# A change to a kernel

A Trainium2 kernel in Tile. Each change is traced through the code before it is run; then its result is given, and at the end why.

## The inputs

From the reference program:

~~~python
D_MODEL = 1024
BATCH = 1
SEQ = 256
DEPTH = 1
GRID_W = 64
CTX_LEN = 256
N_MOD = 6
EPS = 1e-6
HGRN_HEADS = 8
HGRN_DK = 128
HGRN_DV = 128
HGRN_W = HGRN_HEADS * HGRN_DK
HGRN_CHUNK = 64
ATT_HEADS = 8
ATT_KV_HEADS = 2
ATT_GROUPS = ATT_HEADS // ATT_KV_HEADS
HEAD_DIM = 128
ATT_W = ATT_HEADS * HEAD_DIM
KV_W = ATT_KV_HEADS * HEAD_DIM
ROPE_AXIS_DIM = HEAD_DIM // 2
ROPE_THETA = 10000.0
Q_BLOCK = 128
N_BRANCH = 2
N_EXPERTS = 32
TOP_K = 4
D_EXPERT = 1024
SWIGLU_LIMIT = 7.0
SWIGLU_ALPHA = 1.702
IN_SIZES = (HGRN_W, HGRN_W, HGRN_W, HGRN_W, HGRN_W, ATT_W, KV_W, KV_W, D_MODEL, D_MODEL)
IN_COLS = sum(IN_SIZES)
kernel_name = "hybrid_hgrn2_gqa_moe_dit_layer"
_drawn_inputs = setup_inputs
def setup_inputs(seed: int = 0) -> dict:
    key = jax.random.key(seed)
    ks = jax.random.split(key, 24)
    f32 = jnp.float32
    D = D_MODEL
    def nrm(k, shape, scale):
        return jax.random.normal(k, shape, f32) * scale
    return {
        "x": nrm(ks[0], (BATCH, SEQ, D), 1.0),
        "c": nrm(ks[1], (BATCH, D), 1.0),
        "ctx": nrm(ks[2], (BATCH, CTX_LEN, D), 1.0),
        "c_ctx": nrm(ks[3], (D,), 1.0),
        "w_mod": nrm(ks[4], (DEPTH, D, N_MOD * D), 0.5 * D ** -0.5),
        "b_mod": nrm(ks[5], (DEPTH, N_MOD * D), 0.02),
        "norm_g": 1.0 + nrm(ks[6], (DEPTH, 4, D), 0.05),
        "w_in": nrm(ks[7], (DEPTH, D, IN_COLS), D ** -0.5),
        "hgrn_lb": nrm(ks[8], (2, DEPTH + 1, HGRN_W), 0.1) + jnp.arange(DEPTH + 1, dtype=f32)[None, :, None],
        "hgrn_norm_g": 1.0 + nrm(ks[9], (DEPTH, HGRN_DV), 0.05),
        "qk_norm_g": 1.0 + nrm(ks[10], (DEPTH, 2, HEAD_DIM), 0.05),
        "w_branch": nrm(ks[11], (DEPTH, N_BRANCH, HGRN_W, D), HGRN_W ** -0.5),
        "w_out": nrm(ks[12], (DEPTH, D, D), D ** -0.5),
        "router_w": nrm(ks[13], (DEPTH, D, N_EXPERTS), D ** -0.5),
        "router_b": nrm(ks[14], (DEPTH, N_EXPERTS), 0.01),
        "w_up": nrm(ks[15], (DEPTH, N_EXPERTS, D, 2 * D_EXPERT), D ** -0.5),
        "b_up": nrm(ks[16], (DEPTH, N_EXPERTS, 2 * D_EXPERT), 0.02),
        "w_down": nrm(ks[17], (DEPTH, N_EXPERTS, D_EXPERT, D), D_EXPERT ** -0.5),
        "b_down": nrm(ks[18], (DEPTH, N_EXPERTS, D), 0.02),
    }
def setup_inputs(seed=0):
    import zlib
    import numpy as np
    out = dict(_drawn_inputs(seed))
    spreads = {}
    factors = {'qk_norm_g': 4.889, 'router_b': 2.841, 'b_up': 8.0, 'b_down': 8.0}
    for name, (base, spread) in spreads.items():
        noise = np.random.default_rng([zlib.crc32(name.encode()), seed]).standard_normal(out[name].shape)
        drawn = base * np.exp(spread * noise) if base else spread * noise
        out[name] = __import__('jax').numpy.asarray(drawn.astype(out[name].dtype))
    for name, factor in factors.items():
        out[name] = (out[name] * factor).astype(out[name].dtype)
    return out
~~~

## The kernel

This version passes the check below. Parts that the changes do not touch are left out, as marked.

~~~python
import itertools
import numpy as np
import concourse.bass as bass
import concourse.tile as tile
from concourse import bass_utils, mybir
from concourse.bass import ds
from concourse.masks import make_identity
from concourse._compat import with_exitstack
F32 = mybir.dt.float32
F32R = mybir.dt.float32r
BF16 = mybir.dt.bfloat16
I32 = mybir.dt.int32
U8 = mybir.dt.uint8
AF = mybir.ActivationFunctionType
ALU = mybir.AluOpType
AX = mybir.AxisListType
PSUM = bass.MemoryType.PSUM
DRAM = bass.MemoryType.DRAM
P = 128
D = 1024
KT = 8
T = 256
EPS = 1e-6
NE = 32
CAP = 64
NPAIR = NE // 2
def view(ap, dims, offset=0):
    a = ap[:] if not isinstance(ap, bass.AP) else ap
    return bass.AP(a.tensor, a.offset + offset, [a.ap[0]] + [list(d) for d in dims])
@with_exitstack
def hybrid_layer(ctx, tc, x, c, ctx_in, c_ctx, w_mod, b_mod, norm_g, w_in, hgrn_lb, hgrn_norm_g,
# ... lines 32 to 35 left out
    cp = ctx.enter_context(tc.tile_pool(name="cp", bufs=1))
    dp = ctx.enter_context(tc.tile_pool(name="dp", bufs=1, space=DRAM))
    ident = cp.tile([P, P], F32, name="ident")
    make_identity(nc, ident)
    ones = cp.tile([P, P], F32, name="ones")
    dve.memset(ones, 1.0)
    epsc = cp.tile([P, 1], F32, name="epsc")
    dve.memset(epsc, EPS)
    masks = cp.tile([P, 5, 32], U8, name="masks")
    xt = cp.tile([P, 2, D], F32, name="xt")
    mod = cp.tile([P, 2, 48], F32, name="mod")
    bT = cp.tile([P, 48], F32, name="bT")
    gT = cp.tile([P, 32], F32, name="gT")
    csT = cp.tile([P, KT, 32], F32, name="csT")
    lb = cp.tile([P, 2, 8], F32, name="lb")
    omlb = cp.tile([P, 2, 8], F32, name="omlb")
    hg = cp.tile([P, 1], F32, name="hg")
    aff0 = cp.tile([P, 2, 8], F32, name="aff0")
    aff2 = cp.tile([P, 8], F32, name="aff2")
    rw = cp.tile([P, KT, NE], F32, name="rw")
    rbias = cp.tile([P, NE], F32, name="rbias")
    comb = cp.tile([P, 2, NE], F32, name="comb")
    posb = cp.tile([P, 2, NE], F32, name="posb")
    iota = cp.tile([P, CAP], F32, name="iota")
    combT = cp.tile([NE, T], F32, name="combT")
    cnt_i = cp.tile([P, 8], I32, name="cnt_i")
    bu3 = cp.tile([96, 2048], BF16, name="bu3")
    sel3 = cp.tile([96, NE], BF16, name="sel3")
    scr = dp.tile([NE, T], F32, name="scr")
    cscr = dp.tile([NE, 1], I32, name="cscr")
    lp = tc.alloc_tile_pool(name="lp", bufs=1)
    ip = tc.alloc_tile_pool(name="ip", bufs=1)
    ps = tc.alloc_tile_pool(name="ps", bufs=1, space=PSUM)
    def mmps(name):
        return ps.tile([P, 512], F32, tag="mm", bufs=4, name=name)
    def hgps(name):
        return ps.tile([P, 512], F32, tag="hg", bufs=2, name=name)
    def trps(name):
        return ps.tile([P, 512], F32, tag="tr", bufs=2, name=name)
    def raw_tile(name):
        return ip.tile([P, 2048], F32, tag="raw", bufs=3, name=name)
    ac = tc.alloc_tile_pool(name="ac", bufs=1, side="right")
    xp = tc.alloc_tile_pool(name="xp", bufs=1, side="right")
    crow = xp.tile([16, P], F32, name="crow")
    nc.sync.dma_start(crow[0:8], c.rearrange("b (k p) -> (b k) p", p=P))
    nc.sync.dma_start(crow[8:16], c_ctx.rearrange("(k p) -> k p", p=P))
    small = xp.tile([16, P], F32, name="small")
    nc.scalar.dma_start(small, b_mod[:, 0:2048].rearrange("l (k p) -> (l k) p", p=P))
    small_g = xp.tile([8, P], F32, name="small_g")
    nc.scalar.dma_start(small_g, norm_g[:, 0].rearrange("l (k p) -> (l k) p", p=P))
    small_2 = xp.tile([28, 256], F32, name="small_2")
    nc.scalar.dma_start(small_2[0:16], b_mod[:, 2048:6144].rearrange("l (k p) -> (l k) p", p=256))
    nc.scalar.dma_start(small_2[16:28], norm_g[:, 1:4].rearrange("l n (k p) -> (l n k) p", p=256))
    small_l = xp.tile([32, P], F32, name="small_l")
    nc.scalar.dma_start(small_l, hgrn_lb.rearrange("d l (k p) -> (d l k) p", p=P))
    xn = xp.tile([P, 4, D], F32, tag="xn", name="xn")
    xnT = xp.tile([P, KT, 512], F32, name="xnT")
    nc.sync.dma_start(xt, x.rearrange("b (t p) d -> p (b t) d", p=P))
    nc.sync.dma_start(xn[:, 2:4], ctx_in.rearrange("b (t p) d -> p (b t) d", p=P))
    def preload(func, nm):
        d = cp.tile([P, 1], F32, tag="dummy", bufs=2, name="d" + nm)
        tc.keep_in_program_order(act.activation(d, epsc, func))
    preload(AF.Sigmoid, "s0")
    csig = xp.tile([16, P], F32, name="csig")
# ... lines 100 to 114 left out
    lraw = xp.tile([P, 2, 2, 8], F32, name="lraw")
    dve.tensor_copy(lraw, t0[:, 192:224].rearrange("p (d l k) -> p d l k", d=2, l=2))
    def pairs(ap, k):
        return view(ap, [[2, P]], k // 2 * 256 + k % 2)
    def mod_columns(pm, f, rows, dims, start, nm):
        nb = f // P
        mr = lp.tile([P, 512], F32, tag="lt", bufs=2, name="mr" + nm)
        act.copy(mr[:, 0:f], pm[:, 0:f])
        pt = trps("pmt" + nm)
        for b in range(nb):
            src = mr[:, b * P:(b + 1) * P] if start < 16 else pairs(mr[:], b)
            pe.transpose(pt[:, b * P:(b + 1) * P], src, ident)
        for r in range(rows):
            md = [[dims[0], 2], [dims[1], 2], [1, nb]]
            dve.tensor_tensor(view(mod, md, r * 48 + start), view(pt, [[64, 2], [32, 2], [P, nb]], r),
                              view(bT, md, start), op=ALU.add)
    def mod_first(hv):
        pm = trps(f"pm0{hv}")
        wv = w_mod[0, :, 0:2048].rearrange("(q k p) (i f) -> p q k i f", k=2, p=P, i=2)
        for q in range(4):
            if q % 2 == 0:
                wq = lp.tile([P, 2, 2, 2, 512], F32, tag=("oh", "oa")[q // 2], name=f"wm0{hv}{q}")
# ... lines 137 to 143 left out
        mod_columns(pm, 256, 2, (8, 2), 4 * hv, f"0{hv}")
    def mod_steps(ch, acc):
        for k in range(KT):
            wr = raw_tile(f"wm{ch}_{k}")
# ... lines 148 to 159 left out
    def row_bcast(dst, psum, m, g, nm):
        col = lp.tile([P, 8], F32, tag="rbc", name="rbc" + nm)
        dve.tensor_mul(col, m, g)
        for hf in range(2):
            dg = lp.tile([P, 4, P], F32, tag="lt", bufs=2, name=f"rbd{nm}{hf}")
            dve.tensor_tensor(dg, view(ident, [[0, 4], [1, P]]), view(col, [[1, 4], [0, P]], 4 * hf), op=ALU.mult)
            pb = psum(f"rbp{nm}{hf}")
            pe.matmul(pb, ones, dg.rearrange("p a b -> p (a b)"), start=True, stop=True)
            c0 = 0
            for d in dst:
                w = min(d.shape[1], 512)
                for c in range(c0, c0 + d.shape[1], w):
                    if c // 512 == hf:
                        act.copy(d[:, c - c0:c - c0 + w].rearrange("q (j p i) -> q j i p", p=P, i=2),
                                 pb[:, c % 512:c % 512 + w].rearrange("q (j i p) -> q j i p", p=P, i=2))
                c0 += d.shape[1]
    def rstd_of(dst, ssq, n):
        act.activation(dst, ssq, AF.Sqrt, bias=epsc[:, 0:1], scale=1.0 / n)
        dve.reciprocal(dst, dst)
    def slab(src, nm, wr=None):
        wr = raw_tile("w" + nm) if wr is None else wr
        nc.sync.dma_start(wr.rearrange("p (k f) -> p k f", k=KT), src.rearrange("(k p) f -> p k f", p=P))
        def half(hf):
            hl = ip.tile([P, 2, 4, 256], F32R, tag="hl", bufs=2, name=f"hl{nm}{hf}")
            hi, lo = hl[:, 0], hl[:, 1]
            split(hi, lo, wr[:, hf * 1024:(hf + 1) * 1024].rearrange("p (k f) -> p k f", k=4))
            return hi, lo
        return half
    def split(hi, lo, src):
        act.copy(hi, src)
        dve.tensor_sub(lo, src, hi)
    def halves(t):
        return [t[:, 0:4], t[:, 4:8]]
    def mm3(o, a, b, k, opens, closes):
        i = pe.matmul(o, a[0], b[0], start=k == 0 and opens, stop=False)
        if k == 0 and not opens:
            tc.keep_in_program_order(i)
        pe.matmul(o, a[0], b[1], start=False, stop=False)
        pe.matmul(o, a[1], b[0], start=False, stop=k == KT - 1 and closes)
    def chan_major(sl, mh, ml, n, outs, hfs=(0, 1)):
        for hf in hfs:
            hi, lo = sl(hf)
            for cc in range(2):
                for kk in range(4):
                    k = hf * 4 + kk
                    wh, wl = hi[:, kk, cc * P:(cc + 1) * P], lo[:, kk, cc * P:(cc + 1) * P]
                    mm3(outs[cc], (wh, wl), (mh[hf][:, kk, 0:n], ml[hf][:, kk, 0:n]), k,
                        cc == 0 or n == 512, cc == 1 or n == 512)
    def tok_major(sl, mh, ml, tts, outs, hfs=(0, 1), closes=False):
        for hf in hfs:
            hi, lo = sl(hf)
            for i, tt in enumerate(tts):
                for kk in range(4):
                    k = hf * 4 + kk
                    th, tl = mh[hf][:, kk, tt * P:(tt + 1) * P], ml[hf][:, kk, tt * P:(tt + 1) * P]
                    mm3(outs[i], (th, tl), (hi[:, kk], lo[:, kk]), k, i % 2 == 0, i % 2 == 1 or closes)
    ssq = xp.tile([P, 4], F32, name="ssq")
    rs0 = xp.tile([P, 4], F32, name="rs0")
    for tt in range(4):
# ... lines 219 to 224 left out
        for tt in range(4):
            pe.transpose(pt[:, tt * P:(tt + 1) * P], xn[:, tt, k * P:(k + 1) * P], ident)
        act.copy(xnT[:, k], pt)
    uhl = [ip.tile([P, 2, 4, 512], F32R, tag="u", bufs=2, name=n) for n in ("uh", "ul")]
    uh, ul = [[t[:, hv] for hv in range(2)] for t in uhl]
    wi = w_in[0]
    def modulated(hv):
        ks_ = slice(4 * hv, 4 * hv + 4)
        for r in range(2):
            dve.scalar_tensor_tensor(aff0[:, r, ks_], mod[:, r, 8 + 4 * hv:12 + 4 * hv], 1.0, gT[:, ks_],
                                     op0=ALU.add, op1=ALU.mult)
        for k in range(4 * hv, 4 * hv + 4):
            for r in range(2):
                sl = xnT[:, k, r * 256:(r + 1) * 256]
                act.activation(sl, sl, AF.Identity, bias=mod[:, r, k:k + 1], scale=aff0[:, r, k:k + 1])
            dve.tensor_copy(uh[hv][:, k % 4], xnT[:, k])
            dve.tensor_sub(ul[hv][:, k % 4], xnT[:, k], uh[hv][:, k % 4])
    def part(sl, hf):
        hl = sl(hf)
        return lambda h: hl if h == hf else sl(h)
    def both(sl):
        hl = [sl(hf) for hf in range(2)]
        return lambda h: hl[h]
# ... lines 248 to 251 left out
    sl_i = slab(wi[:, 1024:1280], "i0", xp.tile([P, 4, D], F32, tag="xn", name="wi0").rearrange("p a b -> p (a b)")[:, 0:2048])
# ... lines 253 to 265 left out
    ropec = xp.tile([P, 2, P], F32, name="ropec")
    ropes = xp.tile([P, 2, P], F32, name="ropes")
    nc.sync.dma_start(ropec, rope_c.rearrange("(t p) d -> p t d", p=P))
    nc.sync.dma_start(ropes, rope_s.rearrange("(t p) d -> p t d", p=P))
    qkg = ac.tile([P, 2, P], F32, name="qkg")
    nc.sync.dma_start(qkg, qk_norm_g.rearrange("l a d -> (l a) d").partition_broadcast(P))
    rcs = []
    for i in range(2):
        cg = ac.tile([P, 2, P], F32, name=f"cg{i}")
        sg_ = ac.tile([P, 2, P], F32, name=f"sgr{i}")
# ... lines 276 to 283 left out
    lmax = xp.tile([P, 2, 8], F32, name="lmax")
# ... lines 285 to 287 left out
    lexp = xp.tile([P, 2, 2, 8], F32, name="lexp")
# ... lines 289 to 293 left out
    mrow = xp.tile([P, 32], I32, name="mrow")
    pool.iota(mrow, [[1, 32]], base=0, channel_multiplier=0)
    mcol = xp.tile([P, 32], I32, name="mcol")
# ... lines 297 to 299 left out
    mrf = xp.tile([P, 32], F32, name="mrf")
    dve.tensor_copy(mrf, mrow)
    mge = xp.tile([P, 2, 32], F32, name="mge")
# ... lines 303 to 306 left out
    ioti = xp.tile([P, CAP], I32, name="ioti")
# ... lines 308 to 310 left out
    mod1 = mod_steps(1, lp.tile([P, 2048], F32, tag="yh", name="macc1"))
    ohb = lp.tile([P, 2, KT, T], F32R, tag="oh", name="ohb")
    ohh, ohl = ohb[:, 0], ohb[:, 1]
    hp_ = tc.alloc_tile_pool(name="hp", bufs=1, side="right", reuse_waits="tile")
    L = 2 * T
    def hgrn_pair(pr_, qT, gsl, fl3, fc, vt):
        kek = lp.tile([P, 4096], F32, tag="oa", name=f"ke{pr_}")
# ... lines 318 to 343 left out
        st = hp_.tile([P, 4, P], F32, tag="st", name=f"st{pr_}")
        act.activation(st.rearrange("p a b -> p (a b)"), pst, AF.Copy, scale=-1.0)
        ks = hp_.tile([P, 2, L], F32, tag="ks", name=f"ks{pr_}")
        dve.tensor_scalar(ks, fl3[:, 0:2], -1.0, 1.0, op0=ALU.mult, op1=ALU.add)
        kd = hp_.tile([P, L], F32, tag="kd", name=f"kd{pr_}")
        dve.tensor_add(kd, ks[:, 0], ks[:, 1])
        qp = hp_.tile([P, 2, L], F32, tag="qp", name=f"qp{pr_}")
        dve.tensor_tensor(qp, view(qT, [[0, 2], [1, L]]), fl3[:, 1:3], op=ALU.mult)
        am = hp_.tile([P, 2, 2, T], F32, tag="am", name=f"am{pr_}")
        ad = hp_.tile([P, 4, 32], F32, tag="ad", name=f"ad{pr_}")
        pd = hgps(f"pd{pr_}")
        for tt in range(4):
# ... lines 356 to 360 left out
        for l in range(8):
# ... lines 362 to 403 left out
            if l < 7:
                tn = hp_.tile([P, 3, nb], F32, tag=f"tn{l}", name=f"tn{pr_}_{l}")
# ... lines 406 to 420 left out
        rs = ks[:, 1]
# ... lines 422 to 428 left out
    def up_bias(q):
        cs = slice(q * 512, (q + 1) * 512)
        bf_ = lp.tile([P, 512], F32, tag="lt", bufs=2, name=f"bf{q}")[0:NE]
        nc.scalar.dma_start(bf_, b_up[0, :, cs])
        for i in range(3):
            dve.tensor_copy(bu3[32 * i:32 * i + 32, cs], bf_)
            if i < 2:
                dve.tensor_sub(bf_, bf_, bu3[32 * i:32 * i + 32, cs])
    for pr_ in range(4):
        c0 = pr_ * 256
        for _ in range((0, 1, 1, 1)[pr_]):
            next(mod1)
        fl3 = hp_.tile([P, 3, L], F32, tag="fl3", name=f"fl3_{pr_}")
        fc = hp_.tile([P, 2, L], F32, tag="fc", name=f"fc_{pr_}")
        for d in range(2):
# ... lines 444 to 449 left out
            for cc in range(2):
                h = 2 * pr_ + cc
                sg = hp_.tile([P, 512], F32, tag="sg", bufs=2, name=f"sg{h}{d}")
# ... lines 453 to 458 left out
        for _ in range((0, 1, 1, 0)[pr_]):
# ... lines 460 to 466 left out
        vt = hp_.tile([P, 4, 256], F32, tag="vt", bufs=2, name=f"vt{pr_}")
# ... lines 468 to 470 left out
        for _ in range((0, 1, 1, 1)[pr_]):
# ... lines 472 to 474 left out
        qT = hp_.tile([P, 2, T], F32, tag="qT", name=f"qT{pr_}")
        act.copy(qT.rearrange("p a b -> p (a b)"), pq)
        sl = slab(wi[:, 4096 + c0:4096 + c0 + 256], f"g{pr_}")
        pg = mmps(f"pg{pr_}")
        chan_major(sl, uh, ul, T, [pg[:, 0:T], pg[:, T:512]])
        gsl = hp_.tile([P, 2, T], F32, tag="gsl", name=f"gsl{pr_}")
# ... lines 481 to 484 left out
    vah = ac.tile([P, 4, 256], F32R, name="vah")
    val = ac.tile([P, 4, 256], F32R, name="val")
    khT = ac.tile([P, 2, 512], F32R, name="khT")
    klT = ac.tile([P, 2, 512], F32R, name="klT")
    kss = ac.tile([P, 4, 2], F32, name="kss")
    qss = ac.tile([P, 2, 8], F32, name="qss")
    junk = ac.tile([P, P], F32, name="junk")
    def rope(dst, src, tab, tt, tmp):
        cg, sg_ = tab
        n = dst.shape[1]
        dve.tensor_tensor(dst, src, view(cg, [[0, n], [1, P]], tt * P), op=ALU.mult)
        for b in range(2):
            sb = src.rearrange("p n (a b f) -> p n a b f", a=2, b=2)
            tb = tmp.rearrange("p n (a b f) -> p n a b f", a=2, b=2)
            s5 = sg_.rearrange("p t (a b f) -> p t a b f", a=2, b=2)
            f0 = s5[:, tt, :, b]
            f0 = bass.AP(f0.tensor, f0.offset, [f0.ap[0], [0, n], f0.ap[1], f0.ap[2]])
            dve.tensor_tensor(tb[:, :, :, b], sb[:, :, :, 1 - b], f0, op=ALU.mult)
        dve.tensor_add(dst, dst, tmp)
# ... lines 504 to 506 left out
    for tt in range(4):
# ... lines 508 to 511 left out
        kr = ac.tile([P, 2, P], F32, tag="kr", bufs=2, name=f"kr{tt}")
        if tt < 2:
            tmp = ac.tile([P, 2, P], F32, tag="rtmp", bufs=1, name=f"ktmp{tt}")
# ... lines 515 to 530 left out
    oab = lp.tile([P, 2, KT, T], F32R, tag="oa", name="oab")
    oah, oal = oab[:, 0], oab[:, 1]
    for j in range(4):
# ... lines 534 to 536 left out
        for tt in range(2):
# ... lines 538 to 540 left out
            qr = ac.tile([P, 2, P], F32, tag="kr", bufs=2, name=f"qr{j}{tt}")
            tmp = ac.tile([P, 2, P], F32, tag="rtmp", bufs=1, name=f"qtmp{j}{tt}")
# ... lines 543 to 549 left out
    qrs = ac.tile([P, 2, 8], F32, name="qrs")
# ... lines 551 to 553 left out
    at = tc.alloc_tile_pool(name="at", bufs=1, side="right", reuse_waits="tile")
    mod2 = mod_steps(2, at.tile([P, 2048], F32, name="macc2"))
    def attn_head(h):
        g = h // 4
        ph = at.tile([P, 4, T], F32R, tag="ph", bufs=2, name=f"ph{h}")
        pl_ = at.tile([P, 4, T], F32R, tag="pl", bufs=2, name=f"plo{h}")
        for tt in range(2):
# ... lines 561 to 565 left out
            mx = at.tile([P, 4], F32, tag="mx", bufs=4, name=f"mx{h}{tt}")
            dve.reduce_max(mx[:, 0:1], pss, axis=AX.X)
            dve.tensor_scalar(mx[:, 1:2], mx[:, 0:1], qrs[:, tt, h:h + 1], -1.0, op0=ALU.mult, op1=ALU.mult)
            pr = at.tile([P, 512], F32, tag="pr", bufs=3, name=f"pr{h}{tt}")
# ... lines 570 to 583 left out
    yh = lp.tile([P, KT, T], F32, tag="yh", name="yh")
    def branch(br, j):
        sl = slab(wi[:, 6656 + br * 1024 + j * 256:6656 + br * 1024 + (j + 1) * 256], f"ga{br}{j}")
        pg = mmps(f"pga{br}{j}")
        chan_major(sl, uh, ul, T, [pg[:, 0:T], pg[:, T:512]])
        sg = lp.tile([P, 512], F32, tag="lt", bufs=2, name=f"sgm{br}{j}")
# ... lines 590 to 604 left out
        for _ in range((0, 0, 1, 1, 1, 1, 2, 2)[h]):
# ... lines 606 to 608 left out
    yTb = lp.tile([P, 2, KT, T], F32R, tag="oh", name="yTb")
# ... lines 610 to 615 left out
    mp = tc.alloc_tile_pool(name="mp", bufs=1, side="right", reuse_waits="tile")
    g1row = lp.tile([P, 2048], F32, tag="yh", name="g1row")
# ... lines 618 to 624 left out
    dve.tensor_tensor(rw, rw, view(aff2, [[1, KT], [0, NE]]), op=ALU.mult)
    lx = mp.tile([P, 2, NE], F32, name="lx")
    for tt in range(2):
        plx = hgps(f"plx{tt}")[:, 0:NE]
        for hf in range(2):
# ... lines 630 to 632 left out
            xq = lp.tile([P, 512], F32, tag="lt", bufs=2, name=f"xq{tt}{hf}")
# ... lines 634 to 638 left out
    tri = mp.tile([P, P], BF16, name="tri")
    onesb = mp.tile([P, P], BF16, name="onesb")
# ... lines 641 to 643 left out
    yg = mp.tile([P, 2, D], F32, tag="wd", name="yg")
    ssy = mp.tile([P, 2, 4], F32, name="ssy")
    ssx = mp.tile([P, 2, 2], F32, name="ssx")
    rsy = mp.tile([P, 2], F32, name="rsy")
    rsx = mp.tile([P, 2], F32, name="rsx")
    ply = [hgps(f"ply{tt}")[:, 0:NE] for tt in range(2)]
    for j in range(4):
# ... lines 651 to 660 left out
        cs = slice(j * 256, (j + 1) * 256)
        for tt in range(2):
# ... lines 663 to 666 left out
        for tt in range(2):
            for k in range(2):
                pe.transpose(pt[:, (2 * tt + k) * P:(2 * tt + k + 1) * P], pairs(yg[:, tt], 2 * j + k), ident)
        yq = lp.tile([P, 512], F32, tag="lt", bufs=2, name=f"yq{j}")
        dve.tensor_copy(yq[:, 0:256], pt[:, 0:256])
        act.copy(yq[:, 256:512], pt[:, 256:512])
        for tt in range(2):
# ... lines 674 to 677 left out
    lg = mp.tile([P, 2, NE], F32, name="lg")
    l2 = mp.tile([P, 2, NE], F32, name="l2")
    sel = mp.tile([P, 2, NE], BF16, name="sel")
    nsel = mp.tile([P, 2, NE], F32, name="nsel")
    nmx = mp.tile([P, 2, 4], F32, name="nmx")
    m8s = [mp.tile([P, 8], F32, tag="m8", bufs=2, name=f"m8{tt}") for tt in range(2)]
    for tt in range(2):
        dve.reduce_sum(rsy[:, tt:tt + 1], ssy[:, tt], axis=AX.X)
        rstd_of(rsy[:, tt:tt + 1], rsy[:, tt:tt + 1], D)
        for hf in range(2):
# ... lines 688 to 710 left out
    cntf = mp.tile([P, NE], F32, name="cntf")
    act.copy(cntf, ppos[:, 2 * NE:3 * NE])
    ps.release()
    ps = tc.alloc_tile_pool(name="ps2", bufs=1, space=PSUM, reuse_waits="tile")
    def misc(name):
        return ps.tile([P, 512], F32, tag="ms", bufs=2, name=name)
    def matmul(*args, **kw):
        tc.keep_in_program_order(pe.matmul(*args, **kw))
    def transpose(*args):
        tc.keep_in_program_order(pe.transpose(*args))
    acc = [[ps.tile([P, 512], F32, tag=f"acc{tt}{n}", name=f"acc{tt}{n}") for n in range(2)] for tt in range(2)]
    state = {}
    def combine_weights():
        for tt in range(2):
            act.activation(lg[:, tt], lg[:, tt], AF.Exp, bias=nmx[:, tt, 0:1])
            dve.tensor_mul(lg[:, tt], lg[:, tt], sel[:, tt])
            dve.reduce_sum(nmx[:, tt, 1:2], lg[:, tt], axis=AX.X)
            dve.reciprocal(nmx[:, tt, 2:3], nmx[:, tt, 1:2])
            dve.tensor_scalar(comb[:, tt], lg[:, tt], nmx[:, tt, 2:3], None, op0=ALU.mult)
        comr = nsel
        dve.tensor_scalar(comr, posb, float(CAP), None, op0=ALU.is_ge)
        dve.tensor_mul(comr, comr, comb)
        pct = misc("pct")
        for tt in range(2):
            transpose(pct[0:NE, tt * P:(tt + 1) * P], comb[:, tt], ident)
            transpose(pct[0:NE, T + tt * P:T + (tt + 1) * P], comr[:, tt], ident)
        dve.tensor_copy(combT, pct[0:NE, 0:T])
        combrT = mp.tile([NE, T], F32, tag="cw", bufs=3, name="combrT")
        dve.tensor_copy(combrT, pct[0:NE, T:2 * T])
        nc.gpsimd.dma_start(scr, combrT)
        cnti = mp.tile([P, NE], I32, name="cnti")
        dve.tensor_copy(cnti, cntf)
        nc.gpsimd.dma_start(cscr.rearrange("e o -> o e"), cnti[0:1])
        cm8 = mp.tile([P, 8], F32, name="cm8")
        dve.max(cm8, cntf)
        dve.tensor_copy(cnt_i, cm8)
        state["most"] = nc.values_load(cnt_i[0:1, 0:1], min_val=0, max_val=T)
        for tt in range(2):
            for n in range(2):
                matmul(acc[tt][n], combT[:, tt * P:(tt + 1) * P], bd[n], start=True, stop=False)
    up_slots = itertools.cycle([(mp, "wu", 3)] * 3 + [(ip, "u", 2)] * 2 + [(lp, "oa", 1), (lp, "oh", 1)])
    dn_slots = itertools.cycle([(ip, "raw", 3)] * 3 + [(ip, "hl", 2)] * 2 + [(mp, "wd", 1)])
    parts = [(0, 512), (512, 256), (768, 256)]
    def up_piece(e, j):
        pl, tag, n = next(up_slots)
        wt = pl.tile([P, 4096], F32, tag=tag, bufs=n, name=f"wu{e}_{j}")
        nc.sync.dma_start(wt, w_up[0, e, j * 256:(j + 1) * 256].rearrange("(p i) f -> p (i f)", i=2))
        return wt.rearrange("p (i f) -> p i f", i=2)
    def down_piece(e, q):
        pl, tag, n = next(dn_slots)
        wt = pl.tile([P, 2048], F32, tag=tag, bufs=n, name=f"wd{e}_{q}")
        nc.sync.dma_start(wt, w_down[0, e, q * 256:(q + 1) * 256].rearrange("(p i) f -> p (i f)", i=2))
        return wt.rearrange("p (i f) -> p i f", i=2)
    def part_piece(e, c0, w, q0, nq):
        pl, tag, n = next(dn_slots)
        wt = pl.tile([P, 2048], F32, tag=tag, bufs=n, name=f"wl{c0}_{q0}").rearrange("p (q i f) -> p q i f", q=nq, i=2)
        for q in range(nq):
            nc.sync.dma_start(wt[:, q], w_down[0, e, (q0 + q) * 256:(q0 + q + 1) * 256, c0:c0 + w]
                              .rearrange("(p i) f -> p i f", i=2))
        return wt
    def gather(g):
        oh = mp.tile([P, 2, 4, CAP], F32, tag="oh", bufs=1, name=f"oh{g}")
        for tt in range(2):
            dve.tensor_tensor(oh[:, tt], view(iota, [[0, 4], [1, CAP]]),
                              view(posb, [[1, 4], [0, CAP]], tt * NE + 4 * g), op=ALU.is_equal)
            act.activation(oh[:, tt], oh[:, tt], AF.Copy, scale=rsx[:, tt:tt + 1])
        xe = lp.tile([P, KT, 4 * CAP], F32, tag="yh", name=f"xe{g}")
        def part(k):
            pg = misc(f"pgx{g}{k}")[:, 0:4 * CAP]
            for tt in range(2):
                matmul(pg, pairs(xt[:, tt], k), oh[:, tt].rearrange("p e s -> p (e s)"), start=tt == 0, stop=tt == 1)
            if k % 2 == 0:
                act.activation(xe[:, k], pg, AF.Identity, bias=mod[:, 0, 24 + k:25 + k], scale=aff2[:, k:k + 1])
            else:
                dve.tensor_scalar(xe[:, k], pg, aff2[:, k:k + 1], mod[:, 0, 24 + k:25 + k], op0=ALU.mult, op1=ALU.add)
        return xe, part
    def scatter_weights(e):
        ow = mp.tile([P, 2, 2, CAP], F32, tag="ow", bufs=2, name=f"ow{e}")
        pt = misc(f"pcw{e}")
        for tt in range(2):
            dve.tensor_scalar(ow[:, tt], view(iota, [[0, 2], [1, CAP]]), posb[:, tt, e:e + 1], comb[:, tt, e:e + 1],
                              op0=ALU.is_equal, op1=ALU.mult)
            transpose(pt[:, tt * P:(tt + 1) * P], ow[:, tt].rearrange("p e s -> p (e s)"), ident)
        cw = mp.tile([P, T], F32, tag="cw", bufs=3, name=f"cw{e}")
        act.copy(cw, pt[:, 0:T])
        return cw
    def swiglu(glu_ps, lin_ps, gl, sg):
        dve.tensor_scalar(gl, glu_ps, 7.0, None, op0=ALU.min)
        act.activation(sg, gl, AF.Sigmoid, scale=1.702)
        dve.tensor_mul(gl, gl, sg)
        dve.tensor_scalar(sg, lin_ps, -7.0, 7.0, op0=ALU.max, op1=ALU.min)
        dve.scalar_tensor_tensor(gl, sg, 1.0, gl, op0=ALU.add, op1=ALU.mult)
        return gl
    def up(e, xe, part=None):
        el = e % 4
        pu = [ps.tile([P, 512], F32, tag=f"up{i}", name=f"pu{e}_{i}") for i in range(2)]
        bl = view(sel3, [[0, CAP]], e)
        for i in range(2):
            for hf in range(2):
                matmul(pu[i][hf * CAP:(hf + 1) * CAP], bl,
                          bu3[:, i * 1024 + hf * 512:i * 1024 + (hf + 1) * 512], start=True, stop=False)
        for k in range(KT):
            if k % 2 == 0:
                wt = up_piece(e, k // 2)
            if part and k + 2 < KT:
                part(k + 2)
            lhs = xe[:, k, el * CAP:(el + 1) * CAP]
            for i in range(2):
                for hf in range(2):
                    matmul(pu[i][hf * CAP:(hf + 1) * CAP], lhs,
                              wt[:, k % 2, i * 1024 + hf * 512:i * 1024 + (hf + 1) * 512],
                              start=False, stop=k == KT - 1)
        a, sg = [lp.tile([P, 512], F32, tag="lt", bufs=2, name=f"{n}{e}") for n in ("gl", "sg")]
        nh = 2 if e == NE - 1 else 1
        for hf in range(nh):
            cs = slice(hf * 512 // nh, (hf + 1) * 512 // nh)
            swiglu(pu[0][:, cs], pu[1][:, cs], a[:, cs], sg[:, cs])
        return a
    def transposed(e, a):
        pt = misc(f"pat{e}")
        for b in range(4):
            transpose(pt[:, b * P:(b + 1) * P], pairs(a[:], b), ident)
        aT = mp.tile([P, 4, P], F32, tag="aT", bufs=2, name=f"aT{e}")
        act.copy(aT.rearrange("p a b -> p (a b)"), pt)
        return aT
    def down(e, aT):
        py = misc(f"py{e}")
        for q in range(4):
            wt = down_piece(e, q)
            for i in range(2):
                k = 2 * q + i
                for n in range(2):
                    matmul(py[n * CAP:(n + 1) * CAP], aT[:, k % 4, (k // 4) * CAP:(k // 4 + 1) * CAP],
                              wt[:, i, n * 512:(n + 1) * 512], start=k == 0, stop=k == KT - 1)
        ysb = mp.tile([P, 512], F32, tag="ysb", bufs=2, name=f"ysb{e}")
        act.copy(ysb, py)
        return ysb
    def scatter(cw, ysb):
        for tt in range(2):
            for n in range(2):
                r = slice(n * CAP, (n + 1) * CAP)
                matmul(acc[tt][n], cw[r, tt * P:(tt + 1) * P], ysb[r], start=False, stop=False)
    bd = [mp.tile([P, 512], F32, tag="ysb", bufs=2, name=f"bd{n}")[0:NE] for n in range(2)]
    for n in range(2):
        nc.gpsimd.dma_start(bd[n], b_down[0, :, n * 512:(n + 1) * 512])
    xe, part = gather(0)
    part(0)
    part(1)
    act_of, sums = {}, []
    def second(e):
        aT, cw = transposed(e, act_of.pop(e)), scatter_weights(e)
        if sums:
            scatter(*sums.pop())
        sums.append((cw, down(e, aT)))
    for e in range(NE - 1):
        act_of[e] = up(e, xe, part if e == 0 else None)
        if e == 0:
            combine_weights()
        else:
            second(e - 1)
        if e % 4 == 3:
            xe, part = gather(e // 4 + 1)
            for k in range(KT):
                part(k)
    second(NE - 2)
    scatter(*sums.pop())
    with tc.If(state["most"] > CAP):
        xf = mp.tile([P, 2, D], F32, tag="wd", bufs=1, name="xf")
        for tt in range(2):
            dve.tensor_scalar(xf[:, tt], xt[:, tt], rsx[:, tt:tt + 1], None, op0=ALU.mult)
        tTf = ip.tile([P, KT, T], F32, tag="hl", bufs=2, name="tTf")
# ... lines 882 to 887 left out
        with tc.For_i(0, NE, 1) as ev:
            ci = mp.tile([1, 1], I32, tag="ci", name="ci")
            nc.gpsimd.dma_start(ci, cscr[ds(ev, 1)])
            load = nc.values_load(ci, min_val=0, max_val=T)
            with tc.If(load > CAP):
                cr = mp.tile([P, 2], F32, tag="cr", name="cr")
                nc.gpsimd.dma_start(cr, scr[ds(ev, 1)].rearrange("e (t p) -> p (e t)", p=P))
                aTf = mp.tile([P, KT, T], F32, tag="wd", bufs=1, name="aTf")
                def piece(src, nm):
                    wt = ip.tile([P, 2048], F32, tag="raw", bufs=3, name=nm).rearrange("p (k f) -> p k f", k=KT)
                    for j in range(4):
                        nc.gpsimd.dma_start(wt[:, 2 * j:2 * j + 2],
                                            src[:, j * 256:(j + 1) * 256].rearrange("e (p i) f -> p (e i) f", i=2))
                    return wt
                for s in range(4):
                    bb = lp.tile([P, 512], F32, tag="lt", bufs=2, name=f"fbb{s}")
# ... lines 904 to 909 left out
                    for tt in range(2):
                        hb = lp.tile([P, 512], F32, tag="lt", bufs=2, name=f"fh{s}{tt}")
                        for i in range(2):
                            pu = ps.tile([P, 512], F32, tag=f"up{i}", name=f"fpu{s}{tt}{i}")[:, 0:256]
# ... lines 914 to 917 left out
                        gf = [mp.tile([P, T], F32, tag="ow", bufs=2, name=f"f{n}{s}{tt}") for n in ("gl", "sg")]
# ... lines 919 to 924 left out
                for s in range(4):
                    cs = slice(s * 256, (s + 1) * 256)
                    wt = piece(w_down[0, ds(ev, 1), :, cs], f"fwd{s}")
                    for tt in range(2):
# ... lines 929 to 931 left out
                        fy = lp.tile([P, 512], F32, tag="lt", bufs=2, name=f"fy{s}{tt}")
# ... lines 933 to 936 left out
    e = NE - 1
    g3 = [mp.tile([P, 512], F32, tag=t, bufs=n, name="g3" + t) for t, n in (("oh", 1), ("aT", 2))]
    row_bcast(g3, misc, mod[:, 0, 40:48], gT[:, 24:32], "b")
    aT = transposed(e, up(e, xe))
    cw = scatter_weights(e)
    preload(AF.Sqrt, "sq1")
    jk = lp.tile([P, 512], F32, tag="lt", bufs=2, name="jk")
    fs = mp.tile([P, 2, len(parts)], F32, name="fs")
    rsf = mp.tile([P, 2], F32, name="rsf")
    og = lp.tile([P, 2, D], F32, tag="yh", name="og")
    for n, (c0, w) in enumerate(parts):
        cs, bs = slice(c0, c0 + w), slice(c0 % 512, c0 % 512 + w)
        py = misc(f"py{e}_{n}")[:, 0:w]
        nq = 1024 // w
        wt = [part_piece(e, c0, w, q0, nq) for q0 in range(0, 4, nq)]
# ... lines 952 to 956 left out
        ysb = mp.tile([P, 512], F32, tag="ysb", bufs=2, name=f"ysb{e}_{n}")[:, 0:w]
        dve.tensor_copy(ysb, py)
        for tt in range(2):
# ... lines 960 to 965 left out
    for n, (c0, w) in enumerate([(0, 256), (256, 384), (640, 384)]):
        for tt in range(2):
# ... lines 968 to 975 left out
_INS = ["x", "c", "ctx", "c_ctx", "w_mod", "b_mod", "norm_g", "w_in", "hgrn_lb", "hgrn_norm_g", "qk_norm_g",
        "w_branch", "w_out", "router_w", "router_b", "w_up", "b_up", "w_down", "b_down"]
def _rope_tables():
    pos = np.arange(T)
    inv = (np.float32(10000.0) ** (-np.arange(0, 64, 2, dtype=np.float32) / np.float32(64))).astype(np.float32)
    cs, sn = [], []
    for axis in (pos // 64, pos % 64):
        ang = axis.astype(np.float32)[:, None] * inv[None, :]
        co, si = np.cos(ang), np.sin(ang)
        cs += [co, co]
        sn += [-si, si]
    return np.concatenate(cs, 1).astype(np.float32), np.concatenate(sn, 1).astype(np.float32)
def kernel(**inputs):
# ... lines 989 to 992 left out
    rc, rs = _rope_tables()
    named += [("rope_c", rc), ("rope_s", rs)]
    for name, a in named:
        arrays[f"in_{name}_dram"] = a
        args.append(nc.dram_tensor(f"in_{name}_dram", a.shape, mybir.dt.from_np(a.dtype), kind="ExternalInput").ap())
    args.append(nc.dram_tensor("out_0_dram", (1, T, D), F32, kind="ExternalOutput").ap())
# ... lines 999 to 1003 left out
~~~

## The check

Each version is built for the chip and then run in the instruction-level simulator with its race detector on. The run must end, and the outputs must be finite and agree with the reference within bounds. A version can fail by a data race, a semaphore race, a deadlock, NaN or inf, wrong values, a read of memory that it has not written, or a refusal by the build. The simulator fills memory that was never written with NaN and refuses most reads of bytes that still belong to an earlier tile. Tile gives a tile its slot at its first write; tiles of one tag take their slots in the order in which the code first writes them, while other ready work may be reordered; a deadlock over slots is found when the kernel is built. The race detector takes semaphore waits and drains, with what follows from them, as order. Queue order serves between TensorE's matmuls and transposes, except in the row-tile case below; on another engine it does not order a compute instruction's write after an earlier compute instruction's read, whatever the distance. It also counts as data races, when nothing orders them, two engines on one PSUM bank and 32-partition quadrant, reads included; two matmuls from different row tiles of one tiling mode into one bank and quadrant; and two Pool instructions in which different Q7 cores both read or both write the same 16 partitions, the cores being counted from each operand's start partition. A wait on an engine's compute instruction covers its earlier compute instructions. Most reads of SBUF or PSUM bytes last written under another tensor's name are refused, padding included.

## Change 1, to the kernel above

~~~diff
--- before.py
+++ after.py
@@ -57,7 +57,7 @@
     comb = cp.tile([P, 2, NE], F32, name="comb")
     posb = cp.tile([P, 2, NE], F32, name="posb")
     iota = cp.tile([P, CAP], F32, name="iota")
-    combT = cp.tile([NE, T], F32, name="combT")
+    combT = cp.tile([P, T], F32, name="combT")
     cnt_i = cp.tile([P, 8], I32, name="cnt_i")
     bu3 = cp.tile([96, 2048], BF16, name="bu3")
     sel3 = cp.tile([96, NE], BF16, name="sel3")
@@ -157,11 +157,11 @@
             pe.matmul(pm[32 * j:32 * j + 32], ones[:, 0:32], acc[:, j * 512:(j + 1) * 512], start=True, stop=True)
         mod_columns(pm, 512, 1, (8, 4), 16 * ch, str(ch))
         yield
-    def row_bcast(dst, psum, m, g, nm):
+    def row_bcast(dst, psum, m, g, nm, dgs=None):
         col = lp.tile([P, 8], F32, tag="rbc", name="rbc" + nm)
         dve.tensor_mul(col, m, g)
         for hf in range(2):
-            dg = lp.tile([P, 4, P], F32, tag="lt", bufs=2, name=f"rbd{nm}{hf}")
+            dg = lp.tile([P, 4, P], F32, tag="lt", bufs=2, name=f"rbd{nm}{hf}") if dgs is None else dgs[hf]
             dve.tensor_tensor(dg, view(ident, [[0, 4], [1, P]]), view(col, [[1, 4], [0, P]], 4 * hf), op=ALU.mult)
             pb = psum(f"rbp{nm}{hf}")
             pe.matmul(pb, ones, dg.rearrange("p a b -> p (a b)"), start=True, stop=True)
@@ -718,56 +718,84 @@
         tc.keep_in_program_order(pe.matmul(*args, **kw))
     def transpose(*args):
         tc.keep_in_program_order(pe.transpose(*args))
-    acc = [[ps.tile([P, 512], F32, tag=f"acc{tt}{n}", name=f"acc{tt}{n}") for n in range(2)] for tt in range(2)]
-    state = {}
-    def combine_weights():
+    def upps(e):
+        return [ps.tile([P, 512], F32, tag=f"up{i}", name=f"pu{e}_{i}") for i in range(2)]
+    def softmax():
         for tt in range(2):
             act.activation(lg[:, tt], lg[:, tt], AF.Exp, bias=nmx[:, tt, 0:1])
             dve.tensor_mul(lg[:, tt], lg[:, tt], sel[:, tt])
             dve.reduce_sum(nmx[:, tt, 1:2], lg[:, tt], axis=AX.X)
             dve.reciprocal(nmx[:, tt, 2:3], nmx[:, tt, 1:2])
             dve.tensor_scalar(comb[:, tt], lg[:, tt], nmx[:, tt, 2:3], None, op0=ALU.mult)
+        cm8 = mp.tile([P, 8], F32, name="cm8")
+        dve.max(cm8, cntf)
+        dve.tensor_copy(cnt_i, cm8)
+    def combine_weights(bd):
         comr = nsel
         dve.tensor_scalar(comr, posb, float(CAP), None, op0=ALU.is_ge)
         dve.tensor_mul(comr, comr, comb)
+        combr = mp.tile([P, 2, P], F32, tag="ow", bufs=2, name="combr")
+        dve.tensor_copy(combr.rearrange("p t (r e) -> p t r e", r=4), view(comb, [[NE, 2], [0, 4], [1, NE]]))
         pct = misc("pct")
         for tt in range(2):
-            transpose(pct[0:NE, tt * P:(tt + 1) * P], comb[:, tt], ident)
+            transpose(pct[:, tt * P:(tt + 1) * P], combr[:, tt], ident)
             transpose(pct[0:NE, T + tt * P:T + (tt + 1) * P], comr[:, tt], ident)
-        dve.tensor_copy(combT, pct[0:NE, 0:T])
-        combrT = mp.tile([NE, T], F32, tag="cw", bufs=3, name="combrT")
+        dve.tensor_copy(combT, pct[:, 0:T])
+        combrT = mp.tile([NE, T], F32, tag="ow", bufs=2, name="combrT")
         dve.tensor_copy(combrT, pct[0:NE, T:2 * T])
         nc.gpsimd.dma_start(scr, combrT)
         cnti = mp.tile([P, NE], I32, name="cnti")
         dve.tensor_copy(cnti, cntf)
         nc.gpsimd.dma_start(cscr.rearrange("e o -> o e"), cnti[0:1])
-        cm8 = mp.tile([P, 8], F32, name="cm8")
-        dve.max(cm8, cntf)
-        dve.tensor_copy(cnt_i, cm8)
-        state["most"] = nc.values_load(cnt_i[0:1, 0:1], min_val=0, max_val=T)
         for tt in range(2):
             for n in range(2):
-                matmul(acc[tt][n], combT[:, tt * P:(tt + 1) * P], bd[n], start=True, stop=False)
-    up_slots = itertools.cycle([(mp, "wu", 3)] * 3 + [(ip, "u", 2)] * 2 + [(lp, "oa", 1), (lp, "oh", 1)])
-    dn_slots = itertools.cycle([(ip, "raw", 3)] * 3 + [(ip, "hl", 2)] * 2 + [(mp, "wd", 1)])
+                rs = slice(CAP * n, CAP * n + NE)
+                matmul(acc[tt][n], combT[rs, tt * P:(tt + 1) * P], bd[rs], start=False, stop=False)
     parts = [(0, 512), (512, 256), (768, 256)]
+    MID = 15
+    class Ring:
+        def __init__(self, slots, pieces):
+            self.slots, self.pieces, self.n = itertools.cycle(slots), pieces, len(slots)
+            self.sent, self.got, self.limit = {}, 0, len(pieces)
+        def send(self):
+            if len(self.sent) + self.got < self.limit:
+                i = len(self.sent) + self.got
+                self.sent[i] = self.pieces[i](*next(self.slots))
+        def fill(self, n):
+            for _ in range(n):
+                self.send()
+        def take(self):
+            return self.sent[self.got]
+        def done(self):
+            del self.sent[self.got]
+            self.got += 1
+            self.send()
     def up_piece(e, j):
-        pl, tag, n = next(up_slots)
-        wt = pl.tile([P, 4096], F32, tag=tag, bufs=n, name=f"wu{e}_{j}")
-        nc.sync.dma_start(wt, w_up[0, e, j * 256:(j + 1) * 256].rearrange("(p i) f -> p (i f)", i=2))
-        return wt.rearrange("p (i f) -> p i f", i=2)
+        def send(pl, tag, n):
+            wt = pl.tile([P, 4096], F32, tag=tag, bufs=n, name=f"wu{e}_{j}")
+            nc.sync.dma_start(wt, w_up[0, e, j * 256:(j + 1) * 256].rearrange("(p i) f -> p (i f)", i=2))
+            return wt.rearrange("p (i f) -> p i f", i=2)
+        return send
     def down_piece(e, q):
-        pl, tag, n = next(dn_slots)
-        wt = pl.tile([P, 2048], F32, tag=tag, bufs=n, name=f"wd{e}_{q}")
-        nc.sync.dma_start(wt, w_down[0, e, q * 256:(q + 1) * 256].rearrange("(p i) f -> p (i f)", i=2))
-        return wt.rearrange("p (i f) -> p i f", i=2)
+        def send(pl, tag, n):
+            wt = pl.tile([P, 2048], F32, tag=tag, bufs=n, name=f"wd{e}_{q}")
+            nc.sync.dma_start(wt, w_down[0, e, q * 256:(q + 1) * 256].rearrange("(p i) f -> p (i f)", i=2))
+            return wt.rearrange("p (i f) -> p i f", i=2)
+        return send
     def part_piece(e, c0, w, q0, nq):
-        pl, tag, n = next(dn_slots)
-        wt = pl.tile([P, 2048], F32, tag=tag, bufs=n, name=f"wl{c0}_{q0}").rearrange("p (q i f) -> p q i f", q=nq, i=2)
-        for q in range(nq):
-            nc.sync.dma_start(wt[:, q], w_down[0, e, (q0 + q) * 256:(q0 + q + 1) * 256, c0:c0 + w]
-                              .rearrange("(p i) f -> p i f", i=2))
-        return wt
+        def send(pl, tag, n):
+            wt = pl.tile([P, 2048], F32, tag=tag, bufs=n, name=f"wl{c0}_{q0}").rearrange("p (q i f) -> p q i f", q=nq, i=2)
+            for q in range(nq):
+                nc.sync.dma_start(wt[:, q], w_down[0, e, (q0 + q) * 256:(q0 + q + 1) * 256, c0:c0 + w]
+                                  .rearrange("(p i) f -> p i f", i=2))
+            return wt
+        return send
+    ups = Ring([(mp, "wu", 3)] * 3 + [(ip, "u", 2)] * 2 + [(lp, "oa", 1), (lp, "oh", 1)],
+               [up_piece(e, j) for e in range(NE) for j in range(4)])
+    downs = Ring([(ip, "raw", 3)] * 3 + [(ip, "hl", 2)] * 2 + [(mp, "wd", 1)],
+                 [down_piece(e, q) for e in range(NE - 1) for q in range(4)]
+                 + [part_piece(NE - 1, c0, w, q0, 1024 // w) for c0, w in parts for q0 in range(0, 4, 1024 // w)])
+    downs.limit = 4 * (MID + 1)
     def gather(g):
         oh = mp.tile([P, 2, 4, CAP], F32, tag="oh", bufs=1, name=f"oh{g}")
         for tt in range(2):
@@ -775,15 +803,18 @@
                               view(posb, [[1, 4], [0, CAP]], tt * NE + 4 * g), op=ALU.is_equal)
             act.activation(oh[:, tt], oh[:, tt], AF.Copy, scale=rsx[:, tt:tt + 1])
         xe = lp.tile([P, KT, 4 * CAP], F32, tag="yh", name=f"xe{g}")
-        def part(k):
-            pg = misc(f"pgx{g}{k}")[:, 0:4 * CAP]
+        def part(k, pg, e0, n):
+            cs = slice(e0 * CAP, (e0 + n) * CAP)
             for tt in range(2):
-                matmul(pg, pairs(xt[:, tt], k), oh[:, tt].rearrange("p e s -> p (e s)"), start=tt == 0, stop=tt == 1)
+                matmul(pg, pairs(xt[:, tt], k), oh[:, tt, e0:e0 + n].rearrange("p e s -> p (e s)"), start=tt == 0, stop=tt == 1)
             if k % 2 == 0:
-                act.activation(xe[:, k], pg, AF.Identity, bias=mod[:, 0, 24 + k:25 + k], scale=aff2[:, k:k + 1])
+                act.activation(xe[:, k, cs], pg, AF.Identity, bias=mod[:, 0, 24 + k:25 + k], scale=aff2[:, k:k + 1])
             else:
-                dve.tensor_scalar(xe[:, k], pg, aff2[:, k:k + 1], mod[:, 0, 24 + k:25 + k], op0=ALU.mult, op1=ALU.add)
+                dve.tensor_scalar(xe[:, k, cs], pg, aff2[:, k:k + 1], mod[:, 0, 24 + k:25 + k], op0=ALU.mult, op1=ALU.add)
         return xe, part
+    def gather_rest(part, g, e0):
+        for k in range(KT):
+            part(k, misc(f"pgx{g}{k}")[:, 0:(4 - e0) * CAP], e0, 4 - e0)
     def scatter_weights(e):
         ow = mp.tile([P, 2, 2, CAP], F32, tag="ow", bufs=2, name=f"ow{e}")
         pt = misc(f"pcw{e}")
@@ -801,25 +832,26 @@
         dve.tensor_scalar(sg, lin_ps, -7.0, 7.0, op0=ALU.max, op1=ALU.min)
         dve.scalar_tensor_tensor(gl, sg, 1.0, gl, op0=ALU.add, op1=ALU.mult)
         return gl
-    def up(e, xe, part=None):
-        el = e % 4
-        pu = [ps.tile([P, 512], F32, tag=f"up{i}", name=f"pu{e}_{i}") for i in range(2)]
-        bl = view(sel3, [[0, CAP]], e)
+    def up_bias_of(e):
+        pu, bl = upps(e), view(sel3, [[0, CAP]], e)
         for i in range(2):
             for hf in range(2):
                 matmul(pu[i][hf * CAP:(hf + 1) * CAP], bl,
-                          bu3[:, i * 1024 + hf * 512:i * 1024 + (hf + 1) * 512], start=True, stop=False)
+                       bu3[:, i * 1024 + hf * 512:i * 1024 + (hf + 1) * 512], start=True, stop=False)
+        return pu
+    def up(e, xe, pu=None):
+        el = e % 4
+        pu = up_bias_of(e) if pu is None else pu
         for k in range(KT):
-            if k % 2 == 0:
-                wt = up_piece(e, k // 2)
-            if part and k + 2 < KT:
-                part(k + 2)
+            wt = ups.take()
             lhs = xe[:, k, el * CAP:(el + 1) * CAP]
             for i in range(2):
                 for hf in range(2):
                     matmul(pu[i][hf * CAP:(hf + 1) * CAP], lhs,
-                              wt[:, k % 2, i * 1024 + hf * 512:i * 1024 + (hf + 1) * 512],
-                              start=False, stop=k == KT - 1)
+                           wt[:, k % 2, i * 1024 + hf * 512:i * 1024 + (hf + 1) * 512],
+                           start=False, stop=k == KT - 1)
+            if k % 2 == 1:
+                ups.done()
         a, sg = [lp.tile([P, 512], F32, tag="lt", bufs=2, name=f"{n}{e}") for n in ("gl", "sg")]
         nh = 2 if e == NE - 1 else 1
         for hf in range(nh):
@@ -836,45 +868,59 @@
     def down(e, aT):
         py = misc(f"py{e}")
         for q in range(4):
-            wt = down_piece(e, q)
+            wt = downs.take()
             for i in range(2):
                 k = 2 * q + i
                 for n in range(2):
                     matmul(py[n * CAP:(n + 1) * CAP], aT[:, k % 4, (k // 4) * CAP:(k // 4 + 1) * CAP],
                               wt[:, i, n * 512:(n + 1) * 512], start=k == 0, stop=k == KT - 1)
+            downs.done()
         ysb = mp.tile([P, 512], F32, tag="ysb", bufs=2, name=f"ysb{e}")
         act.copy(ysb, py)
         return ysb
-    def scatter(cw, ysb):
+    def scatter(e, cw, ysb):
         for tt in range(2):
             for n in range(2):
                 r = slice(n * CAP, (n + 1) * CAP)
-                matmul(acc[tt][n], cw[r, tt * P:(tt + 1) * P], ysb[r], start=False, stop=False)
-    bd = [mp.tile([P, 512], F32, tag="ysb", bufs=2, name=f"bd{n}")[0:NE] for n in range(2)]
-    for n in range(2):
-        nc.gpsimd.dma_start(bd[n], b_down[0, :, n * 512:(n + 1) * 512])
+                matmul(acc[tt][n], cw[r, tt * P:(tt + 1) * P], ysb[r], start=e == 0, stop=False)
+    ups.fill(4)
+    downs.fill(4)
+    ups.fill(ups.n - 4)
+    downs.fill(downs.n - 4)
+    pu = up_bias_of(0)
     xe, part = gather(0)
-    part(0)
-    part(1)
+    for k in range(KT):
+        if k % 2 == 0:
+            pg = ps.tile([P, 512], F32, tag=f"acc{k // 4}{k // 2 % 2}", name=f"pgf{k}")
+        part(k, pg[:, (k % 2) * CAP:(k % 2 + 1) * CAP], 0, 1)
+    acc = [[ps.tile([P, 512], F32, tag=f"acc{tt}{n}", name=f"acc{tt}{n}") for n in range(2)] for tt in range(2)]
     act_of, sums = {}, []
     def second(e):
         aT, cw = transposed(e, act_of.pop(e)), scatter_weights(e)
         if sums:
             scatter(*sums.pop())
-        sums.append((cw, down(e, aT)))
-    for e in range(NE - 1):
-        act_of[e] = up(e, xe, part if e == 0 else None)
+        sums.append((e, cw, down(e, aT)))
+    for e in range(MID + 1):
+        act_of[e] = up(e, xe, pu if e == 0 else None)
         if e == 0:
-            combine_weights()
-        else:
+            softmax()
+            gather_rest(part, 0, 1)
+            second(0)
+        elif e > 1:
             second(e - 1)
-        if e % 4 == 3:
+        if e == 5:
+            bd = mp.tile([P, 512], F32, tag="aT", bufs=2, name="bd")
+            for n in range(2):
+                nc.gpsimd.dma_start(bd[CAP * n:CAP * n + NE], b_down[0, :, n * 512:(n + 1) * 512])
+        if e == 6:
+            combine_weights(bd)
+        if e % 4 == 3 and e < MID:
             xe, part = gather(e // 4 + 1)
-            for k in range(KT):
-                part(k)
-    second(NE - 2)
+            gather_rest(part, e // 4 + 1, 0)
+    second(MID)
     scatter(*sums.pop())
-    with tc.If(state["most"] > CAP):
+    most = nc.values_load(cnt_i[0:1, 0:1], min_val=0, max_val=T)
+    with tc.If(most > CAP):
         xf = mp.tile([P, 2, D], F32, tag="wd", bufs=1, name="xf")
         for tt in range(2):
             dve.tensor_scalar(xf[:, tt], xt[:, tt], rsx[:, tt:tt + 1], None, op0=ALU.mult)
@@ -934,11 +980,24 @@
                         dve.tensor_scalar(fy[:, 256:384], ident, cr[:, tt:tt + 1], None, op0=ALU.mult)
                         pe.matmul(acc[tt][s // 2][:, s % 2 * 256:s % 2 * 256 + 256], fy[:, 256:384], fy[:, 0:256],
                                   start=False, stop=False)
+    downs.limit = len(downs.pieces)
+    downs.fill(downs.n)
+    for e in range(MID + 1, NE):
+        if e % 4 == 0:
+            xe, part = gather(e // 4)
+            gather_rest(part, e // 4, 0)
+        act_of[e] = up(e, xe)
+        if e == NE - 2:
+            pl, tag, n = next(ups.slots)
+            g3t = pl.tile([P, 4096], F32, tag=tag, bufs=n, name="g3t")
+            g3 = [g3t[:, 0:512], g3t[:, 512:1024]]
+            row_bcast(g3, misc, mod[:, 0, 40:48], gT[:, 24:32], "b",
+                      [g3t[:, 512 * i:512 * i + 512].rearrange("p (a b) -> p a b", a=4) for i in (2, 3)])
+        if e > MID + 1:
+            second(e - 1)
     e = NE - 1
-    g3 = [mp.tile([P, 512], F32, tag=t, bufs=n, name="g3" + t) for t, n in (("oh", 1), ("aT", 2))]
-    row_bcast(g3, misc, mod[:, 0, 40:48], gT[:, 24:32], "b")
-    aT = transposed(e, up(e, xe))
-    cw = scatter_weights(e)
+    aT, cw = transposed(e, act_of.pop(e)), scatter_weights(e)
+    scatter(*sums.pop())
     preload(AF.Sqrt, "sq1")
     jk = lp.tile([P, 512], F32, tag="lt", bufs=2, name="jk")
     fs = mp.tile([P, 2, len(parts)], F32, name="fs")
@@ -948,12 +1007,14 @@
         cs, bs = slice(c0, c0 + w), slice(c0 % 512, c0 % 512 + w)
         py = misc(f"py{e}_{n}")[:, 0:w]
         nq = 1024 // w
-        wt = [part_piece(e, c0, w, q0, nq) for q0 in range(0, 4, nq)]
+        wt = [downs.sent[downs.got + i] for i in range(4 // nq)]
         for k in range(4):
             for hf in range(2):
                 q = 2 * hf + k // 2
                 matmul(py[hf * CAP:(hf + 1) * CAP], aT[:, k, hf * CAP:(hf + 1) * CAP], wt[q // nq][:, q % nq, k % 2],
                           start=k == 0, stop=k == 3)
+        for _ in wt:
+            downs.done()
         ysb = mp.tile([P, 512], F32, tag="ysb", bufs=2, name=f"ysb{e}_{n}")[:, 0:w]
         dve.tensor_copy(ysb, py)
         for tt in range(2):
~~~

### Trace

1. Hunks in order.
- `combT` goes from 32 to 128 partitions, still 1 KiB per partition.
- `row_bcast` gains an optional `dgs` in place of two "lt" tiles.
- `combine_weights` is split. `softmax` makes `comb` and `cnt_i`. `combine_weights(bd)` builds `combr` and `combrT` (tag "ow"), and adds the down bias with `start=False`.
- `Ring` replaces on-demand weight loads: 7 up slots, 6 down slots.
- `part` takes a PSUM view and an expert range. `gather_rest` fills the others.
- `up_bias_of(0)` is hoisted, and `scatter` opens `acc` at e == 0.
- Group 0's first expert is gathered through the tags acc00 to acc11.
- `bd` moves to tag "aT". The If block moves behind expert 15, and `g3` moves into an up slot.
- The tail takes its pieces from `downs`.

2. `combT`, `combr`: `view(comb, [[NE, 2], [0, 4], [1, NE]])` gives 2 × 4 × 32 = 256 elements, matching `combr` split with r=4. Each transpose reads [128,128] and writes `pct[:, tt * P:(tt + 1) * P]`, so partitions 0:32, 32:64, 64:96 and 96:128 all hold comb transposed. `combT` is copied whole from written bytes. The `comr` transposes write `pct[0:NE, 256:512]`, and only those are read. The four transposes share a bank but nothing accumulates there.

3. Bias matmul: for n=1, `rs` is 64:96, with `combT[rs]` and `bd[rs]` both starting at 64, a legal row tile. `bd` receives DMAs on 0:32 and 64:96, exactly the rows read. In the scatters the bank acc[tt][1] gets `cw[64:128]` products. The one is a 32-row tile and the other a 64-row tile, so they are not different row tiles of one tiling mode. Both start at row 64, and acc[tt][0] has both at row 0.

4. Is `acc` opened before any accumulation? e=0 runs up(0), `softmax`, `gather_rest(part, 0, 1)`, `second(0)`; `sums` is empty, so it becomes [(0, cw0, ysb0)]. e=1 runs up(1) only. e=2 runs up(2) and `second(1)`, whose `scatter(0, ...)` has `start=e == 0` true for all four banks over 128 × 512. The next writes use start=False, and the bias comes at e=6. Per bank one `first_mm` sets every bit and nothing later clears them, because every later `acc` write is start=False.

5. acc tags as gather staging: k=0 takes acc00, k=2 acc01, k=4 acc10, k=6 acc11, each for two k. The matmul for k=1 has start=True in the bank where k=0's closed result sits; only bits are cleared, so data at columns 0:64 stays. Could ACT's read of k=0 meet PE's write of k=1, or DVE's read of k=1, in one bank? All are accesses of one tensor `pgf0`, and Tile serialises same-bank pairs of two engines in a tensor: ACT read, PE write, DVE read. The new `acc` tiles are first written at scatter(0), after the readers of `pgf` release the slot.

6. Gather coverage: `part(k, ..., 0, 1)` writes xe columns 0:64 for all eight k before up(0). `gather_rest(part, 0, 1)` has e0=1, cs 64:256, and pg of 192 columns, before up(1). Groups 1, 2, 3 come at e=3, 7, 11; `e < MID` stops e=15, and the second loop gathers at 16, 20, 24, 28. Every group 1..7 is written once, before its first `up`. "oh" bufs=1 is re-written only at gather(1), after all reads of group 0.

7. Ring arithmetic: `send` uses index len(sent)+got. Prefill sends 0..6 for ups. `done` on piece i drops it and sends i+7, into the tag position just released. Middle trip, e=15: pieces 60..63 are consumed and 67..70 sent. `downs` has limit 64, so after `second(15)` sent is empty and got=64. `fill(6)` sends 64..69 at cycle position 64 mod 6 = 4: hl, wd, raw, raw, raw, hl. All six slots are distinct and free after the If. Total downs: 31·4 + 2 + 1 + 1 = 128.

8. Tail: after `second(30)` got=124. n=0 takes sent[124] and sent[125] with nq=2, n=1 takes 126, n=2 takes 127. Shapes: nq·2·w = 2048 every time. `wt[q // nq][:, q % nq, k % 2]` matches the order of pieces (q0 = 0, 2).

9. Does `g3t` steal a slot in use? At e=30, up(30) has consumed piece 123 and got=124; all 128 were sent. Position 128 mod 7 = 2, a "wu" slot. The wu tiles alive latest are 121, 126, 127; 121 belongs to e=30 (pieces 120..123) and is finished. 126 and 127 stay for up(31). No later send occurs. `row_bcast` writes g3t 0:1024 through two full copies and writes scratch 1024:2048 before its matmuls read it. The "lt" tag is no longer touched there, so `act_of[29]` and `act_of[30]` are not crowded by it.

10. Deadlock over "lt": up(2) needs gl2 (slot of sg1) and sg2 (slot of a1), the latter freed by `transposed(1)`. That transpose follows only up(2)'s matmuls on PE; the matmuls do not need sg2. At e=3, pu3 needs the swiglu of e=2, which needs `transposed(1)`, earlier on PE. No cycle.

11. "aT": bd takes aT3's slot at e=5, aT5 takes aT4's, and `combine_weights(bd)` reads bd before aT6 asks for the slot. "ow": combr takes ow4's slot, combrT ow5's, ow6 combr's, ow7 combrT's after its DMA. "cw" with 3 slots holds at most two live. "ysb" holds ysb(e-1) until `scatter`, then ysb(e). None closes a ring.

12. Prefill slots: "u" was uhl, "oa" oab, "oh" yTb, "wd" yg, "raw"/"hl" slabs. Their printed uses all lie above in the code, so each DMA waits for a release that nothing later holds. Weight DMAs go to the sync queue behind the matmuls they wait for.

13. PSUM: ms 2 + acc 4 + up 2 = 8 banks, as before. `pu` for expert 0 opens with sel3/bu3 and stays open in its own two banks until up(0); other matmuls between go elsewhere, so no bits of it are cleared.

14. The If: up pieces 64..70 are in flight or landed across it in wu, u, oa and lp "oh". The printed body uses wd, hl, raw, lt, ow, up0/up1, cr and ci, none of them an `ups` tag, and `downs` is drained. Some body lines are left out and are not judged. `scr`, `cscr` and `cnt_i` are written at e ≤ 6. The overflow sum covers every expert and is additive, so adding it before experts 16..31 leaves the result unchanged. A DMA pending across the inner loop's semaphore reset is Tile's to order; the Trainium skill does not say more.

15. Space: all reused tags keep their sizes (wu 4096, aT 512, ow 256 elements), so no growth arises.

16. Weighing: no printed line gives a failure. The riskiest new access is the reuse of the acc banks as gather staging, closed by the tag's release and by `start=e == 0`. Next is the prefetch held across the If, closed by `downs.limit = 4 * (MID + 1)` and disjoint tags. The forecast is a pass, with some doubt left on the in-flight loads around the conditional.

Verdict before the run: it passes the check (chance of passing: 82 in 100).

### Result

The version passed the check. It also gave the right result on a Trainium2 chip.

## Why change 1 passed

A near version failed with a data race:

~~~text
PsumBankConflict: PSUM bank conflict (core 0): PE WRITE(acc00_5443) and the earlier PE WRITE(acc00_5443) both use PSUM bank 2, partitions 0-31, and nothing orders them: the earlier instruction is PE instruction #4019 and engine PE is only synchronized with PE instructions through #4018. PSUM collision: two Tensor Engine matmuls from different row tiles (stationary operands at SBUF partitions 0 and 32, tiling mode 32x128) write the same PSUM bank quadrant (partitions 0-127 and 0-127) without ordering. The PE array runs different row tiles of one tiling mode concurrently; on trn2 this is NRT error 1004 (PSUM_COLLISION) at 4 or more fp32 columns per matmul and silently wrong sums at 1-2 columns [cut]
~~~

From that version to this one:

~~~diff
--- before.py
+++ after.py
@@ -749,8 +749,7 @@
         nc.gpsimd.dma_start(cscr.rearrange("e o -> o e"), cnti[0:1])
         for tt in range(2):
-            for r in range(4):
-                rs = slice(NE * r, NE * r + NE)
-                matmul(acc[tt][r // 2][:, r % 2 * 256:r % 2 * 256 + 256], combT[rs, tt * P:(tt + 1) * P], bd[rs],
-                       start=False, stop=False, tile_position=(NE * r, 0))
+            for n in range(2):
+                rs = slice(CAP * n, CAP * n + NE)
+                matmul(acc[tt][n], combT[rs, tt * P:(tt + 1) * P], bd[rs], start=False, stop=False)
     parts = [(0, 512), (512, 256), (768, 256)]
     MID = 15
@@ -911,7 +910,7 @@
             second(e - 1)
         if e == 5:
-            bd = mp.tile([P, 256], F32, tag="cw", bufs=3, name="bd")
-            for r in range(4):
-                nc.gpsimd.dma_start(bd[NE * r:NE * r + NE], b_down[0, :, r * 256:(r + 1) * 256])
+            bd = mp.tile([P, 512], F32, tag="aT", bufs=2, name="bd")
+            for n in range(2):
+                nc.gpsimd.dma_start(bd[CAP * n:CAP * n + NE], b_down[0, :, n * 512:(n + 1) * 512])
         if e == 6:
             combine_weights(bd)
~~~

The weak spot is the down bias in `combine_weights`, which adds to banks the scatters hold open. The near version cut it into four 32-row matmuls. With `acc[tt][r // 2]`, r=0 and r=1 (rows 0 and 32) wrote columns 0:256 and 256:512 of one bank, back to back. The message names tensor `acc00`, PSUM bank 2, stationary operands at partitions 0 and 32 and tiling mode 32x128: the pair r=0, r=1 at tt=0. Disjoint columns do not help, because the rule is per bank and quadrant. The message gives it, and the Trainium skill's PSUM page agrees: different row tiles may not access one bank at once, and software must order them.

Here `rs = slice(CAP * n, CAP * n + NE)` with `acc[tt][n]` ties each start row to its own bank: n=0 uses row 0 and `acc[tt][0]`, n=1 uses row 64 and `acc[tt][1]`. Consecutive bias matmuls may run concurrently, yet never in one bank. `bd` is filled at `bd[CAP * n:CAP * n + NE]`, rows 0:32 and 64:96, exactly the rows read, and `combT` holds its copies there too. The scatters into these banks also start at row 0 for n=0 and row 64 for n=1, from `cw[r, ...]` with 64 rows.

The trace in hindsight. The forecast was right. Step 3 decided it: it put the n=1 operands at 64:96, sent them to acc[tt][1], and noted that acc[tt][0] has both kinds of matmul at row 0. The last step ranked the acc staging above this place, while the near version's run shows the bias tiles were where it broke. The recounts hold: 128 down pieces, 64 mod 6 = 4, 128 mod 7 = 2, 8 PSUM banks. Step 14 left the `If` body's omitted lines unjudged and left the order of pending loads to Tile; the pass and the correct chip result show no fault there for the inputs run, but nothing printed shows whether those inputs entered the `If` body.

To carry over. When a short-contraction matmul is split over row tiles, list start row and PSUM bank for each piece, and check that no two pieces from different row tiles of one tiling mode write the same bank and quadrant unordered, even in disjoint columns.
